# A change to a kernel

A Trainium2 kernel in raw Bass. Each change is traced through the code before it is run; then its result is given, and at the end why.

## The inputs

From the reference program:

~~~python
D_MODEL = 1024
BATCH = 1
SEQ = 256
DEPTH = 1
CTX_LEN = 256
GRID_W = 64
D_CONV = 1024
CONV_W = 3
N_Q_HEADS = 8
N_KV_HEADS = 2
HEAD_DIM = 128
GROUP = N_Q_HEADS // N_KV_HEADS
ROPE_THETA = 10000.0
D_FF = 2816
Q_BLOCK = 128
EPS = 1e-6
N_MOD = 9
Q_W = N_Q_HEADS * HEAD_DIM
KV_W = N_KV_HEADS * HEAD_DIM
PIECE_WIDTHS = (D_CONV, D_CONV, D_CONV, Q_W, KV_W, KV_W, 2 * D_MODEL)
D_IN = int(sum(PIECE_WIDTHS))
SPLITS = tuple(int(s) for s in np.cumsum(PIECE_WIDTHS)[:-1])
N_HEADS = 8
HEAD_DIM_2 = 64
N_KV = 2
GROUP_2 = N_HEADS // N_KV
ROT_DIM = HEAD_DIM_2 // 4
ROPE_THETA_2 = 500000.0
CMP_BLOCK = 32
CMP_STRIDE = 16
CMP_HIDDEN = 4 * HEAD_DIM_2
SEL_BLOCK = 64
SEL_TOPK = 16
WINDOW = 512
N_NSA_BRANCHES = 3
ATTN_WIDTH = N_HEADS * HEAD_DIM_2
KV_WIDTH = N_KV * HEAD_DIM_2
POOL_WIDTH = 512
POOL_WINDOWS = (2, 4, 8, 16)
POOL_GROUP = POOL_WIDTH // len(POOL_WINDOWS)
D_FF_2 = 4 * D_MODEL
IN_WIDTH = sum(IN_SIZES)
NEG_INF = -1e30
FORCE_SCORE = 1e4
def setup_inputs(seed=0):
    out = dict(first_inputs(seed))
    for name, value in second_inputs(seed + 1).items():
        if name != "x":
            out[name + "_2"] = value
    return out
def setup_inputs(seed=0):
    import zlib
    import numpy as np
    out = dict(_drawn_inputs(seed))
    spreads = {}
    factors = {'ctx': 5.715,
     'norm1_g': 3.085,
     'norm3_g': 3.623,
     'q_norm_g': 8.0,
     'k_norm_g': 8.0,
     'cmp_pe_k_2': 64.0,
     'cmp_pe_v_2': 8.0}
    for name, (base, spread) in spreads.items():
        noise = np.random.default_rng([zlib.crc32(name.encode()), seed]).standard_normal(out[name].shape)
        drawn = base * np.exp(spread * noise) if base else spread * noise
        out[name] = __import__('jax').numpy.asarray(drawn.astype(out[name].dtype))
    for name, factor in factors.items():
        out[name] = (out[name] * factor).astype(out[name].dtype)
    return out
~~~

## The kernel

This version passes the check below. Parts that the changes do not touch are left out, as marked.

~~~python
import itertools
from contextlib import ExitStack
import concourse.bass as bass
from concourse import mybir
F32 = mybir.dt.float32
F32R = mybir.dt.float32r
ACT = mybir.ActivationFunctionType
ALU = mybir.AluOpType
AX_X = mybir.AxisListType.X
ds = bass.ds
P = 128
D = 1024
KD = D // P
S = 256
CTX = 256
NB = S + CTX
TT = S // P
# ... lines 18 to 20 left out
SLABS = (8, 8, 6)
# ... lines 22 to 35 left out
MOD_ROWS = 32
# ... lines 37 to 45 left out
CB, CS = 32, 16
NC = (S - CB) // CS + 1
# ... lines 48 to 52 left out
SLABS2 = D_FF2 // (8 * P)
# ... lines 54 to 61 left out
V_C, V_N1, V_N2, V_N3, V_F1, V_MIX, V_MLP, V_F2 = 0, *(KD * i for i in range(2, 9))
# ... lines 63 to 76 left out
FIRST = {}
_n = 0
for _name, _units in STAGES:
    FIRST[_name] = _n
    _n += _units
UNITS = _n
SLOT = KD * 2 * P
HALF = SLOT // 2
LANDED = 16
SWAP_BANKS = (2, 3, 0, 3)
def program(nc, a, out):
    with ExitStack() as ctx:
        def sb(name, shape, dt=F32):
            return ctx.enter_context(nc.sbuf_tensor(name, shape, dt))
        def sem(name):
            return ctx.enter_context(nc.semaphore(name))
        raw = sb("raw", [P, 2, SLOT])
# ... lines 94 to 97 left out
        x_hi = sb("x_hi", [P, KD, NB], F32R)
        x_lo = sb("x_lo", [P, KD, NB], F32R)
        h_hi = sb("h_hi", [P, KD, NB], F32R)
        h_lo = sb("h_lo", [P, KD, NB], F32R)
        sq = sb("sq", [P, KD, NB])
        s1 = sb("s1", [P, 2, NB])
        t1 = sb("t1", [P, 2, NB])
# ... lines 105 to 109 left out
        gg = sb("gg", [P, KD])
# ... lines 111 to 141 left out
        ps_u = ctx.enter_context(nc.psum_tensor("ps_u", [P, 4, 512], F32))
# ... lines 143 to 182 left out
        r_ff = q_cur[:, 0, :]
# ... lines 184 to 191 left out
        def vcol(v, m):
            return vec[:, v + m:v + m + 1] if isinstance(m, int) else vec[:, ds(m + v, 1)]
# ... lines 194 to 203 left out
        h_ready = sem("w_hi_ready")
        l_ready = sem("w_lo_ready")
        halves_done = sem("halves_done")
        drained = sem("unit_drained")
# ... lines 208 to 223 left out
        xh_ready = sem("x_hi_ready")
        xl_ready = sem("x_lo_ready")
        x_scaled = sem("x_scaled")
        x_normed = sem("x_normed")
        mods_ready = sem("mods_ready")
        scale_ready = sem("scale_ready")
# ... lines 230 to 235 stand in the diff
        kstat_done = sem("kstat_done")
        kroot_done = sem("kroot_done")
        krecip_done = sem("krecip_done")
# ... lines 239 to 315 left out
        relu_done = sem("relu_done")
# ... lines 317 to 319 left out
        def _(sp):
            def load(pr, k, kcs):
                sp.wait_ge(l_ready, 4 * pr + (2 * k + 2))
                cols = slice(0, kcs * 2 * P)
# ... lines 324 to 374 left out
            for i in range(4):
                chunks = slice(2 * i, 2 * i + 2)
# ... lines 377 to 380 left out
        def _(pool):
            def sums(n, width):
                made = n if n < 3 else n - 1
# ... lines 384 to 399 left out
            def pool_group(i):
# ... lines 401 to 407 left out
                width, step = 1, 0
                bufs = (s1[:, 0, :], s1[:, 1, :])
                while width < w:
                    dst, lo = bufs[step % 2], 2 * width - 1
# ... lines 412 to 439 left out
        def _(act):
            act.dma_start(vec[:], a["vectors"]).then_inc(vec_landed, 16)
            act.dma_start(cst[:, 0:K_R1], a["consts"][:, 0:K_R1]).then_inc(ident_landed, 16)
            def split(pr, k, half):
                if half == 0:
                    act.wait_ge(raw_landed[k % 2], LANDED * pr + LANDED * (k // 2 + 1))
                act.wait_ge(halves_done, 4 * pr + (2 * k + half + 1))
                cols = slice(half * HALF, (half + 1) * HALF)
                act.activation(w_hi[:, k % 2, cols], raw[:, k % 2, cols], ACT.Copy).then_inc(h_ready, 1)
# ... lines 449 to 451 left out
            def done(pr, k):
                act.wait_ge(halves_done, 4 * pr + (2 * k + 6))
            def bank(k, t, n=S):
                return ps_u[:, 2 * (k % 2) + t, 0:n]
            act.wait_ge(vec_landed, 16)
            act.wait_ge(pad_ready, 1)
            for i in range(2):
                act.activation(sc_pad[:, :, i], vec[:, V_C + i * KD:V_C + (i + 1) * KD], ACT.Silu).then_inc(pad_ready, 1)
            def token_squares(half):
                for kc in range(4 * half, 4 * half + 4):
                    act.wait_ge(x_landed[half], 16)
                    act.activation(sq[:, kc, :], x[:, kc, :], ACT.Square).then_inc(sq_ready, 1)
            def prepare_root():
                act.activation(table[:], eps, ACT.Sqrt)
# ... lines 466 to 469 left out
            def norm_hi(i, n, shift):
                for kc in range(KD):
                    act.wait_ge(z_ready, 8 * i + kc + 1)
                    for s, cols in segs(n):
                        ins = act.activation(x_hi[:, kc, cols], sq[:, kc, cols], ACT.Identity,
                                             bias=mods[:, shift * KD + kc, s:s + 1])
                    ins.then_inc(xh_ready, 1)
            def squares(pr, k, m, n):
# ... lines 478 to 488 stand in the diff
                    act.activation(sq[:, m + t, 0:S], x[:, m + t, 0:S], ACT.Square).then_inc(sq_ready, 1)
            def out_step(pr, k0, i, n, last=True, more=True):
                if last and i == 1:
                    prepare_root()
                if last and i in (1, 2):
                    squares(pr, k0 + i - 1, 2 * i - 2, n)
                if last and i == 3:
                    squares(pr, k0 + 2, 4, n)
                    squares(pr, k0 + 3, 6, n)
                elif more:
                    splits(pr, k0 + i + 2)
# ... lines 500 to 502 left out
            prepare_root()
            roots(0, 4)
            splits(0, 0)
            act.wait_ge(mods_ready, 2)
            norm_hi(0, NB, 0)
# ... lines 508 to 514 stand in the diff
                            split(pr + p, k + j + 2, 0)
                            done(pr + p, k + j)
                            act.activation(s1[:, j, 0:n], bank(k + j, 0, n), ACT.Silu).then_inc(silu_done, 1)
                            act.wait_ge(prod_done, c + 2 * p + (j + 1))
# ... lines 519 to 536 stand in the diff
            split(0, FIRST["k"] + 1, 0)
            roots(1, 4)
            split(0, FIRST["k"] + 1, 1)
# ... lines 540 to 542 left out
            done(0, k)
            for t in range(HKV):
                act.activation(s1[:, t, :], bank(k, t, NB), ACT.Square).then_inc(k_squared, 1)
# ... lines 546 to 548 left out
            act.activation(root[:, 0:8], ps_a[:, 1, 8:16], ACT.Sqrt, bias=eps, scale=1.0 / HD).then_inc(kroot_done, 1)
            with act.Fori(0, 2) as p:
                for j in range(2):
# ... lines 552 to 554 left out
                    for t in range(2):
                        act.activation(q_sq[:, 4 * p + (2 * j + t), :], bank(k, t), ACT.Square).then_inc(q_squared, 1)
# ... lines 557 to 577 left out
            def head1(pr, i, first=False):
# ... lines 579 to 581 left out
                for qt in range(TT):
                    act.wait_ge(nb_ready, 2 * h + (qt + 1))
                    act.activation(probs[:, qt, :], ps_a[:, qt, :], ACT.Exp, bias=neg_top[:, qt:qt + 1],
                                   scale=q_scale[:, ds(2 * h + qt, 1)], accum_out=total[:, qt:qt + 1]).then_inc(exp_done, 1)
# ... lines 586 to 598 left out
            with act.Fori(0, 2) as p:
                for j in range(2):
                    k = FIRST["bg"] + j
                    split(p, k + 2, 0)
                    for t in range(2):
                        act.wait_ge(y_done, 4 * p + (2 * j + t + 1))
                        act.activation(h_hi[:, 4 * p + (2 * j + t), 0:S], t1[:, t, 0:S], ACT.Copy).then_inc(yh_done, 1)
                    split(p, k + 2, 1)
            head1_hi(HQ - 1)
            with act.Fori(0, 4) as p:
                for j in range(2):
# ... lines 610 to 612 left out
                    act.activation(x_hi[:, 2 * p + j, 0:S], t1[:, j, 0:S], ACT.Copy).then_inc(zh_done, 1)
                    split(p, k + 2, 1)
            for i in range(4):
                out_step(0, FIRST["wout"], i, S)
            split(0, FIRST["ffn2"] + 1, 0)
# ... lines 618 to 624 stand in the diff
            k = FIRST["kcvc"]
            def queries(g):
                done(0, k + 3 + g)
                for t in range(2):
                    for b in range(2):
                        ins = act.activation(q2[g * DH:(g + 1) * DH, 2 * t + b, :],
                                             ps_u[b * DH:(b + 1) * DH, 2 * ((k + 3 + g) % 2) + t, 0:S],
                                             ACT.Copy, scale=float(DH) ** -0.5)
                ins.then_inc(kv2_copied, 1)
            def hidden_parts(i):
                act.wait_ge(hid_done, i + 1)
                act.activation(hid_parts[:, i, :], ps_a[:, 0, i * CH:(i + 1) * CH], ACT.Copy).then_inc(parts_copied, 1)
# ... lines 637 to 644 left out
            act.activation(g_tok[:], ps_a[:, 1, 0:TT * 3 * H2].rearrange("p (t c) -> p t c", t=TT), ACT.Copy).then_inc(gt_ready, 1)
# ... lines 646 to 661 left out
            def queries_hi(r):
                act.wait_ge(rope2_done, 4 + r)
                for g in range(G2):
                    rows = slice(g * DH, (g + 1) * DH)
# ... lines 666 to 721 left out
            for i in range(4):
# ... lines 723 to 726 left out
                act.activation(h_hi[:, i, S:NB], mixed[:, i, :], ACT.Copy).then_inc(ph_done, 1)
            head_hi(7, 3, 1)
            def gate_sigmoids(u):
                act.wait_ge(drained, FIRST["gates2"] + 2 * u + 4)
                act.activation(gates2[:, 2 * u:2 * u + 2, :, :], gates2[:, 2 * u:2 * u + 2, :, :], ACT.Sigmoid).then_inc(g2_done, 1)
            gate_sigmoids(0)
            for u in range(4):
# ... lines 734 to 739 left out
                act.activation(x_hi[:, 2 * u:2 * u + 2, 0:S], t1[:, 0, :].rearrange("p (m n) -> p m n", m=2), ACT.Copy)\
                   .then_inc(zh_done, 1)
            for i in range(4):
                if i == 0:
# ... lines 744 to 767 stand in the diff
            dve.memset(ones[:], 1.0).then_inc(ones_ready, 1)
            dve.memset(u_pad[:], 0.0).then_inc(l_ready, 4)
            dve.memset(p_pad[:], 0.0).then_inc(drained, 2)
# ... lines 771 to 778 left out
            def split(pr, k, half):
                if half == 0:
                    dve.wait_ge(drained, 2 * pr + k)
                cols = slice(half * HALF, (half + 1) * HALF)
                dve.wait_ge(h_ready, 4 * pr + (2 * k + half + 1))
                dve.tensor_tensor(w_lo[:, k % 2, cols], raw[:, k % 2, cols], w_hi[:, k % 2, cols].bitcast(F32),
                                  ALU.subtract).then_inc(l_ready, 1)
# ... lines 786 to 788 left out
            def done(pr, k):
                dve.wait_ge(halves_done, 4 * pr + (2 * k + 6))
            def bank(k, t, n=S):
                return ps_u[:, 2 * (k % 2) + t, 0:n]
# ... lines 793 to 813 left out
            def modulation(c, chunk, b):
# ... lines 815 to 820 left out
                cols = slice(chunk * KD, (chunk + 1) * KD)
# ... lines 822 to 831 left out
            def spread(n, tiles):
                dve.wait_ge(root_done, n + 1)
                dve.reciprocal(rstd[:, 0:tiles], root[:, 0:tiles]).then_inc(recip_done, 1)
                dve.wait_ge(recip_done, n + 1)
# ... lines 836 to 842 stand in the diff
                        spread_cols = slice(at + cols.start, at + cols.stop)
                        ins = dve.scalar_tensor_tensor(sq[:, kc, cols], x[:, kc, cols], scale(kc, s), ps_a[:, 2, spread_cols],
                                                       ALU.mult, ALU.mult)
                    ins.then_inc(z_ready, 1)
                def lo(kc):
# ... lines 848 to 854 stand in the diff
                for kc in range(ahead):
                    z(kc)
                if between is not None:
                    between()
                for kc in range(KD):
                    if kc + ahead < KD:
                        z(kc + ahead)
                    lo(kc)
            def modulated(i, scale):
                return lambda kc, s: am[:, i, kc, s:s + 1]
            def plain(v):
                return lambda kc, s: vcol(v, kc)
            def add_out(pr, k, m, n, gate, b=None):
                done(pr, k)
                b = k if b is None else b
                for t in range(2):
                    for s, cols in segs(n):
                        if gate is None:
                            ins = dve.tensor_tensor(x[:, m + t, cols], bank(b, t, n)[:, cols], x[:, m + t, cols], ALU.add)
                        else:
# ... lines 875 to 897 stand in the diff
                    split(0, k + 2, 1)
            dve.wait_ge(vec_ready, 1)
# ... lines 900 to 908 left out
            def swiglu(base, count, n, i):
                def gate(m, s):
                    return gate_half[:, i, m, s:s + 1]
                def pair(pr, k, c, m, j):
                    split(pr, k + 2, 0)
                    dve.wait_ge(silu_done, c + 1)
                    dve.tensor_tensor(t1[:, j, 0:n], s1[:, j, 0:n], bank(k, 1, n), ALU.mult).then_inc(prod_done, 1)
# ... lines 916 to 928 stand in the diff
                        for u in range(chunks + 4):
                            if u < chunks:
                                pair(0, base + at + u, count + u, u, u % 2)
                            else:
                                if u == chunks and at == 0:
                                    dve.wait_ge(gate_ready, 1)
                                out_step(0, base + at + chunks, u - chunks, n, gate, chunks == SLABS[2])
                            if at + u < MOD_SUMMED:
                                mod_products(at + u)
                            c, late = divmod(at + u - 2, MOD_QUARTERS)
                            if late == MOD_QUARTERS - 1 and 0 <= c < MOD_SUMMED // MOD_QUARTERS:
                                modulation(2 + c, 2 + c, MOD_BANKS[c])
                                if c == 0:
                                    gates_of(0, 2)
                                if c == 2:
                                    scale_of(1, 4, V_N2)
                        at += chunks + 4
                        count += chunks
# ... lines 947 to 957 stand in the diff
            split(0, FIRST["k"] + 1, 0)
            spread(1, 4)
            split(0, FIRST["k"] + 1, 1)
            dve.wait_ge(scale_ready, 2)
            norm_lo(1, 1, NB, modulated(1, 4), 3)
# ... lines 963 to 970 left out
            for t in range(HKV):
                dve.wait_ge(k_squared, t + 1)
                ins = dve.tensor_scalar(k_all[:, t, :], bank(k, t, NB), vcol(V_KG, 0), None, ALU.mult)
                ins.then_inc(drained if t else k_gained, 1)
# ... lines 975 to 978 left out
            dve.tensor_copy(v_feat[:, 1, :], bank(k + 1, 1, NB)).then_inc(drained, 1)
# ... lines 980 to 1078 left out
            with dve.Fori(0, 2) as p:
                for j in range(2):
# ... lines 1081 to 1090 left out
                    ins.then_inc(drained, 1)
                    split(p, k + 2, 1)
            head1_lo(HQ - 1)
            with dve.Fori(0, 4) as p:
                for j in range(2):
# ... lines 1096 to 1099 left out
                    dve.tensor_tensor(t1[:, j, 0:S], g_conv[:, m, :], bank(k, 0), ALU.mult).then_inc(merge_terms, 1)
                    dve.tensor_tensor(t1[:, j, S:NB], g_attn[:, m, :], bank(k, 1), ALU.mult).then_inc(merge_terms, 1)
                    dve.wait_ge(merge_terms, 6 * p + (3 * j + 2))
                    dve.tensor_tensor(t1[:, j, 0:S], t1[:, j, 0:S], t1[:, j, S:NB], ALU.add).then_inc(merge_terms, 1)
                    dve.wait_ge(zh_done, m + 1)
                    dve.tensor_tensor(x_lo[:, m, 0:S], t1[:, j, 0:S], x_hi[:, m, 0:S].bitcast(F32), ALU.subtract)\
                       .then_inc(drained, 1)
                    split(p, k + 2, 1)
            for i in range(4):
                out_step(0, FIRST["wout"], i, S, lambda m, s: mods[:, 5 * KD + m, s:s + 1])
# ... lines 1110 to 1116 stand in the diff
                dve.memset(cmp_in[t][:, :, :, NC:NCP], 0.0)
            dve.wait_ge(stat_done, 4)
            dve.tensor_scalar(var[:], ps_a[:, 3, 0:2 * TT], 1.0 / D, None, ALU.mult).then_inc(var_steps, 1)
            dve.wait_ge(var_steps, 1)
            dve.tensor_scalar(var[:, 0:TT], var[:, 0:TT], EPS, None, ALU.add).then_inc(var_steps, 1)
# ... lines 1122 to 1133 left out
            for t in range(2):
                dve.tensor_tensor(bank(k, t), bank(k, t), r_mix, ALU.mult).then_inc(kv_scaled, 1)
            for t in range(2):
                dve.wait_ge(kv_scaled, t + 1)
                for g in range(G2):
                    for j in range(2):
                        rows = slice(j * DH, (j + 1) * DH)
# ... lines 1141 to 1157 left out
            def rope2(n, rows, bank_cols, cos, sin, dst=None):
# ... lines 1159 to 1161 left out
                width = rows.shape[-1]
# ... lines 1163 to 1172 left out
            def keys_lo():
                dve.wait_ge(k2_zeroed, 2)
                dve.wait_ge(k2_hi, 2 * G2)
                for g in range(G2):
                    rows = slice(g * DH, (g + 1) * DH)
                    dve.tensor_tensor(k2_st[rows, 1, g, :, :], kk2[rows, :].rearrange("p (b n) -> p b n", b=2),
                                      k2_st[rows, 0, g, :, :].bitcast(F32), ALU.subtract).then_inc(k2_stacked, 1)
            def cmp_keys_lo():
                dve.wait_ge(k2_hi, 4 * G2)
                for g in range(G2):
                    rows = slice(g * DH, (g + 1) * DH)
                    dve.tensor_tensor(kc_st[rows, 1, g, 0:NC], kc_r[rows, 1, :], kc_st[rows, 0, g, 0:NC].bitcast(F32), ALU.subtract)\
                       .then_inc(k2_stacked, 1)
            def queries_lo(r):
                dve.wait_ge(q2_hi, G2 * (r + 1))
                for g in range(G2):
                    rows, others = slice(g * DH, (g + 1) * DH), slice((1 - g) * DH, (2 - g) * DH)
# ... lines 1190 to 1209 left out
            last = CB - 1
# ... lines 1211 to 1223 left out
            def maxima(h, first):
# ... lines 1225 to 1228 left out
                hi = ps_a[:, 0, :].rearrange("p (b n) -> p b n", b=2)
# ... lines 1230 to 1259 left out
            def head_lo(h, r, g):
                dve.wait_ge(oh_ready, HQ + h + 1)
                rows = slice(g * DH, (g + 1) * DH)
                dve.tensor_tensor(h_lo[rows, r, 0:S], ps_a[rows, 2, 0:S], h_hi[rows, r, 0:S].bitcast(F32), ALU.subtract)\
                   .then_inc(o2_done, 1)
            def head(h, r, g, before, first=False):
# ... lines 1266 to 1277 left out
                dve.tensor_tensor(gates2[:, 2 * r + g, :, :], ps_u[:, 2 * (kg % 2):2 * (kg % 2) + 2, 0:S],
                                  r_mix.unsqueeze(1).broadcast_to([P, 2, S]), ALU.mult).then_inc(drained, 1)
# ... lines 1280 to 1292 left out
            for u in range(4):
                k, two = FIRST["merge2"] + u, slice(2 * u, 2 * u + 2)
                split(0, k + 2, 0)
                dve.wait_ge(g2_done, u + 1)
                done(0, k)
                for t in range(2):
                    dve.tensor_tensor(t1[:, t, :].rearrange("p (m n) -> p m n", m=2), gates2[:, two, t, :],
                                      bank(k, t, NB).rearrange("p (m n) -> p m n", m=2), ALU.mult).then_inc(merge_terms, 1)
                dve.wait_ge(merge_terms, 24 + 3 * u + 2)
# ... lines 1302 to 1336 stand in the diff
                dve.scalar_tensor_tensor(x[:, kc, 0:S], x[:, kc, 0:S], vcol(V_F2, kc), ps_a[:, 2, 0:S], ALU.mult, ALU.mult)\
                   .then_inc(x_normed, 1)
        @block.tensor
        def _(pe):
            def turn(dst, src, n=P):
                return pe.transpose(dst, src, ident[0:n, 0:n])
            def stat(n, tiles):
                made = n if n < 3 else n - 1
                for kc in (*range(SUMMED, KD), 0):
                    if kc == 0:
                        pe.wait_ge(sq_sums, (SUMMED - 1) * (made + 1))
# ... lines 1348 to 1353 left out
            def spread(n, tiles):
                pe.wait_ge(diag_done, n + 1)
                pe.matmul(ps_a[:, 2, 0:tiles * P], ones[:], t1[:, 0, 0:tiles * P], start=True, stop=True).then_inc(rb_done, 1)
# ... lines 1357 to 1359 left out
            def mod(u, b, quarter, slot, landed, free):
# ... lines 1361 to 1363 left out
                for kc in range(2):
                    for g in range(P // MOD_ROWS):
                        rows = slice(g * MOD_ROWS, (g + 1) * MOD_ROWS)
# ... lines 1367 to 1374 left out
            def mod_sum(c):
                pe.wait_ge(mod_added, 4 * MOD_QUARTERS * (c + 1))
                pe.wait_ge(mod_turned, c if c >= 3 else 2)
                for v in range(2):
                    for g in range(P // MOD_ROWS):
                        rows = slice(g * MOD_ROWS, (g + 1) * MOD_ROWS)
# ... lines 1381 to 1387 stand in the diff
                for i in range(kcs):
                    if i in (0, 4):
                        pe.wait_ge(l_ready, 4 * pr + (2 * k + 5 + i // 4))
                    part, kc = divmod(i, span)
                    if ready is not None and part == 0:
                        ready(kc)
                    for t in range(2):
# ... lines 1395 to 1403 stand in the diff
            def from_x(n):
# ... lines 1405 to 1410 stand in the diff
            def normed(i):
                return lambda kc: pe.wait_ge(xl_ready, 8 * i + kc + 1)
            def drained_at(pr, k, per=1, step=1):
                return lambda kc: pe.wait_ge(drained, 2 * pr + (k + step * (kc // per) + 3))
            def swiglu(base, i, n):
# ... lines 1416 to 1424 stand in the diff
                            if o < chunks:
                                unit(0, base + k + o, from_x(n), n, ready=normed(i))
                            else:
                                unit(0, base + k + o, from_h(n), n, chunks, ready=drained_at(0, base + k) if o == chunks else None)
                            c, behind = divmod(k + o - 1, MOD_QUARTERS)
                            if behind == MOD_QUARTERS - 1 and c < MOD_SUMMED // MOD_QUARTERS:
                                mod_sum(c)
                            if k + o == MOD_SUMMED + 2:
                                late(MOD_SUMMED)
                else:
                    with pe.Fori(0, 2) as s:
                        slab(s, s * 6, base, SLABS[0])
                    slab(2, 0, base + 24, SLABS[2])
# ... lines 1438 to 1474 left out
            for t in range(HKV):
                for c in range(4):
                    at = 8 + 4 * t + c
# ... lines 1478 to 1497 left out
            def q_stat(i):
                pe.wait_ge(q_squared, 2 * i + 2)
                for h in range(2 * i, 2 * i + 2):
                    for t in range(TT):
                        at = 16 + TT * h + t
# ... lines 1503 to 1598 left out
            def hidden(i):
                pe.wait_ge(cmp_landed[i], 32)
                if i == 0:
                    pe.wait_ge(cmp_ready, 1)
                else:
                    pe.wait_ge(drained, k + 3)
                    pe.wait_ge(parts_copied, 1)
                for l in range(CS):
                    part = slice(l % 4 * G2 * NCP, (l % 4 + 1) * G2 * NCP)
                    ins = pe.matmul(ps_a[part, 0, i * CH:(i + 1) * CH], cmp_in[i][:, l, :, :].rearrange("p g c -> p (g c)"),
                                    cmp_w[i][:, l // 8, (l % 8) * CH:(l % 8 + 1) * CH], start=(l < 4), stop=(l >= CS - 4))
                ins.then_inc(hid_done, 1)
# ... lines 1611 to 1660 left out
            def scores(h, g, first=False):
# ... lines 1662 to 1668 left out
                hi = ps_a[:, 0, :].rearrange("p (b n) -> p b n", b=2)
# ... lines 1670 to 1724 left out
                pe.wait_ge(pl_done, kc + 1)
            with pe.Fori(0, 2) as p:
                for j in range(2):
# ... lines 1728 to 1752 stand in the diff
            spread(5, 2)
def constants():
    import numpy as np
# ... lines 1756 to 1759 left out
    for ax in range(2):
        for i in range(n):
            lo, hi = ax * 2 * n + i, ax * 2 * n + n + i
# ... lines 1763 to 1766 left out
    for ax, pos in enumerate((tok // 64, tok % 64)):
        ang = (pos.astype(f)[:, None] * inv).astype(f).T
        for half in range(2):
            rows = slice(ax * 2 * n + half * n, ax * 2 * n + (half + 1) * n)
# ... lines 1771 to 1776 left out
    for g in range(G2):
        for i in range(rot // 2):
            lo, hi = g * DH + i, g * DH + rot // 2 + i
# ... lines 1780 to 1784 left out
    last = np.arange(NC) * CS + CB - 1
# ... lines 1786 to 1796 left out
def lay_out(i):
    import numpy as np
    f = np.float32
    def rows(w, kc0=0, kcs=KD):
# ... lines 1801 to 1804 left out
    unit = iter(range(UNITS))
# ... lines 1806 to 1808 left out
    def wide(w, col, kc0=0, kcs=KD):
        tiles = rows(w, kc0, kcs)[:, :, col:col + 2 * P]
        put(tiles[:, :, :P], tiles[:, :, P:])
    def pair(w0, col0, w1, col1):
        put(rows(w0)[:, :, col0:col0 + P], rows(w1)[:, :, col1:col1 + P])
    def swiglu(w_in, w_out):
        for s, chunks in enumerate(SLABS):
            for c in range(chunks):
                col = (8 * s + c) * P
                pair(w_in, col, w_in, col + D_FF)
            for o in range(4):
                wide(w_out, o * 2 * P, 8 * s, chunks)
# ... lines 1821 to 1841 left out
    for m in range(0, KD, 2):
        cols = [slice((m + j) * P, (m + j + 1) * P) for j in range(2)]
# ... lines 1844 to 1879 left out
~~~

## The check

Each version is built for the chip and then run in the instruction-level simulator with its race detector on. The run must end, and the outputs must be finite and agree with the reference within bounds. A version can fail by a data race, a semaphore race, a deadlock, NaN or inf, wrong values, a read of memory that it has not written, or a refusal by the build. The simulator fills memory that was never written with NaN and refuses most reads of bytes that still belong to an earlier tile.

## Change 1, to the kernel above

~~~diff
--- before.py
+++ after.py
@@ -230,6 +230,9 @@
         gate_ready = sem("gate_ready")
         silu_done = sem("silu_done")
         prod_done = sem("prod_done")
+        lo_copied = sem("pair_lo_half_copied")
+        halves_summed = sem("pair_halves_summed")
+        out_summed = sem("out_halves_summed")
         hh_done = sem("h_hi_done")
         k_squared = sem("k_squared")
         k_gained = sem("k_gained")
@@ -478,11 +481,11 @@
                 act.wait_ge(drained, 2 * pr + (k + 3))
                 for t in range(2):
                     act.activation(sq[:, m + t, 0:n], x[:, m + t, 0:n], ACT.Square).then_inc(sq_ready, 1)
-            def out_parts(k, m, gain):
+            def out_parts(k, m, dst, gain):
                 split(0, k + 2, 1)
                 act.wait_ge(drained, k + 3)
                 for t in range(2):
-                    act.activation(x_hi[:, m + t, S:NB], x[:, m + t, 0:S], ACT.Identity, scale=gain(m + t)).then_inc(xh_ready, 1)
+                    act.activation(dst[:, m + t, :], x[:, m + t, 0:S], ACT.Identity, scale=gain(m + t)).then_inc(xh_ready, 1)
                 if m < KD - 2:
                     split(0, k + 3, 0)
                 for t in range(2):
@@ -508,7 +511,13 @@
             act.dma_start(cst[:, K_R1:K_END], a["consts"][:, K_R1:K_END]).then_inc(cst_landed, 16)
             act.dma_start(late_w[:], a["late"]).then_inc(late, 16)
             splits(0, 1)
-            def swiglu(base, count, n, mixed_next):
+            def copy_lo(pr, k, j):
+                done(pr, k)
+                b = 2 * (k % 2)
+                act.activation(s1[:, j, :].rearrange("p (t n) -> p t n", t=2), ps_u[:, b:b + 2, S:NB], ACT.Copy).then_inc(lo_copied, 1)
+            def split_ahead(pr, k):
+                split(pr, k + 3, 0)
+            def swiglu(base, count, n):
                 def slab(pr, k, c, chunks, last):
                     with act.Fori(0, chunks // 2) as p:
                         for j in range(2):
@@ -519,18 +528,33 @@
                             act.activation(h_hi[:, 2 * p + j, 0:n], t1[:, j, 0:n], ACT.Copy).then_inc(hh_done, 1)
                             split(pr + p, k + j + 2, 1)
                     for i in range(4):
-                        if last and mixed_next:
-                            if i == 0:
-                                split(0, k + chunks + 2, 0)
-                            if i == 1:
-                                prepare_root()
-                            out_parts(k + chunks + i, 2 * i, lambda m: gg[:, m:m + 1])
-                        else:
-                            out_step(pr, k + chunks, i, n, last)
+                        out_step(pr, k + chunks, i, n, last)
                 with act.Fori(0, 2) as s:
                     slab(s * 6, base, s * 8 + count, SLABS[0], False)
                 slab(0, base + 24, count + 16, SLABS[2], True)
-            swiglu(FIRST["ffn1"], 0, NB, False)
+            def swiglu_wide(base, count):
+                def hidden(pr, k, c, chunks):
+                    with act.Fori(0, chunks // 2) as p:
+                        for j in range(2):
+                            copy_lo(pr + p, k + j, j)
+                            split(pr + p, k + j + 2, 1)
+                            act.wait_ge(halves_summed, c - count + 2 * p + (j + 1))
+                            act.activation(s1[:, j, 0:S], s1[:, j, 0:S], ACT.Silu).then_inc(silu_done, 1)
+                            act.wait_ge(prod_done, c + 2 * p + (j + 1))
+                            act.activation(h_hi[:, 2 * p + j, 0:S], t1[:, j, 0:S], ACT.Copy).then_inc(hh_done, 1)
+                            split_ahead(pr + p, k + j)
+                split(0, base + 2, 0)
+                with act.Fori(0, 2) as s:
+                    hidden(s * 6, base, s * 8 + count, SLABS[0])
+                    for i in range(4):
+                        split(s * 6, base + SLABS[0] + i + 2, 1)
+                        split_ahead(s * 6, base + SLABS[0] + i)
+                hidden(0, base + 24, count + 16, SLABS[2])
+                for i in range(4):
+                    if i == 1:
+                        prepare_root()
+                    out_parts(base + 24 + SLABS[2] + i, 2 * i, x_hi[:, :, S:NB], lambda m: gg[:, m:m + 1])
+            swiglu(FIRST["ffn1"], 0, NB)
             act.wait_ge(cst_landed, 16)
             act.wait_ge(late, 16)
             act.activation(wg_hi[:], wg, ACT.Copy).then_inc(wg_done, 1)
@@ -618,7 +642,7 @@
             roots(2, 2)
             split(0, FIRST["ffn2"] + 1, 1)
             norm_hi(2, S, 6)
-            swiglu(FIRST["ffn2"], 22, S, True)
+            swiglu_wide(FIRST["ffn2"], 22)
             splits(0, FIRST["kcvc"] + 2)
             act.wait_ge(var_steps, 3)
             act.activation(root[:, 0:4], var[:], ACT.Sqrt).then_inc(root_done, 1)
@@ -744,24 +768,36 @@
                     split(0, FIRST["wout2"] + 2, 0)
                 if i == 1:
                     prepare_root()
-                out_parts(FIRST["wout2"] + i, 2 * i, lambda m: vcol(V_MLP, m))
+                out_parts(FIRST["wout2"] + i, 2 * i, x_lo[:, :, 0:S], lambda m: vcol(V_MLP, m))
             roots(4, 2)
             def relu2(pr, k, c, last):
                 with act.Fori(0, 2) as p:
                     for j in range(2):
-                        split(pr + p, k + j + 2, 0)
-                        for t in range(2):
-                            act.wait_ge(relu_done, c - 44 + 4 * p + (2 * j + t + 1))
-                            act.activation(t1[:, t, 0:S], s1[:, t, 0:S], ACT.Square).then_inc(prod_done, 1)
-                        for t in range(2):
-                            act.wait_ge(prod_done, c + 4 * p + (2 * j + t + 1))
-                            act.activation(h_hi[:, 4 * p + (2 * j + t), 0:S], t1[:, t, 0:S], ACT.Copy).then_inc(hh_done, 1)
+                        copy_lo(pr + p, k + j, j)
                         split(pr + p, k + j + 2, 1)
+                        act.wait_ge(relu_done, c - 44 + 2 * p + (j + 1))
+                        act.activation(t1[:, j, :], s1[:, j, :], ACT.Square).then_inc(prod_done, 1)
+                        act.wait_ge(prod_done, c + 2 * p + (j + 1))
+                        act.activation(h_hi[:, ds(4 * p + 2 * j, 2), 0:S], t1[:, j, :].rearrange("p (m n) -> p m n", m=2), ACT.Copy)\
+                           .then_inc(hh_done, 1)
+                        split_ahead(pr + p, k + j)
                 for i in range(4):
-                    out_step(pr, k + 4, i, S, last, not (last and i >= 2))
+                    if last:
+                        if i == 1:
+                            prepare_root()
+                        for o in {1: (0,), 2: (1,), 3: (2, 3)}.get(i, ()):
+                            squares(pr, k + 4 + o, 2 * o, S)
+                        if i < 2:
+                            split(pr, k + 4 + i + 2, 1)
+                        if i < 1:
+                            split_ahead(pr, k + 4 + i)
+                    else:
+                        split(pr, k + 4 + i + 2, 1)
+                        split_ahead(pr, k + 4 + i)
+            split(0, FIRST["ff"] + 2, 0)
             with act.Fori(0, SLABS2 - 1) as s:
-                relu2(s * 4, FIRST["ff"], s * 8 + 44, False)
-            relu2(0, FIRST["ff"] + 8 * (SLABS2 - 1), 44 + 8 * (SLABS2 - 1), True)
+                relu2(s * 4, FIRST["ff"], s * 4 + 44, False)
+            relu2(0, FIRST["ff"] + 8 * (SLABS2 - 1), 44 + 4 * (SLABS2 - 1), True)
             roots(5, 2)
         @block.vector
         def _(dve):
@@ -836,7 +872,7 @@
                 for t in range(tiles):
                     ins = dve.tensor_scalar(t1[:, 0, t * P:(t + 1) * P], ident, rstd[:, t:t + 1], None, ALU.mult)
                 ins.then_inc(diag_done, 1)
-            def norm_lo(n, i, width, scale, shift, at=0, between=None):
+            def norm_lo(n, i, width, scale, shift, at=0, between=None, beside=False):
                 dve.wait_ge(rb_done, n + 1)
                 def z(kc):
                     for s, cols in segs(width):
@@ -848,7 +884,8 @@
                     dve.wait_ge(xh_ready, 8 * i + kc + 1)
                     for s, cols in segs(width):
                         hi = x_hi[:, kc, cols].bitcast(F32)
-                        ins = dve.scalar_tensor_tensor(x_lo[:, kc, cols], sq[:, kc, cols],
+                        dst = x_hi[:, kc, S:NB] if beside else x_lo[:, kc, cols]
+                        ins = dve.scalar_tensor_tensor(dst, sq[:, kc, cols],
                                                        mods[:, shift * KD + kc, s:s + 1], hi, ALU.add, ALU.subtract)
                     ins.then_inc(xl_ready, 1)
                 ahead = 1 if between is None else KD
@@ -875,23 +912,42 @@
                             ins = dve.scalar_tensor_tensor(x[:, m + t, cols], bank(b, t, n)[:, cols], gate(m + t, s),
                                                            x[:, m + t, cols], ALU.mult, ALU.add)
                 ins.then_inc(drained, 1)
-            def out_step(pr, k0, i, n, gate, last=True, more=True):
+            def sum_halves(k, j, c):
+                b = 2 * (k % 2)
+                both = s1[:, j, :].rearrange("p (t n) -> p t n", t=2)
+                dve.wait_ge(lo_copied, c)
+                dve.tensor_tensor(both, ps_u[:, b:b + 2, 0:S], both, ALU.add).then_inc(halves_summed, 1)
+            def add_halves(pr, k, m, gate, made):
+                done(pr, k)
+                for half in (1, 0):
+                    for t in range(2):
+                        if half == 0:
+                            dve.wait_ge(out_summed, 2 * made + (t + 1))
+                        ins = dve.scalar_tensor_tensor(x[:, m + t, 0:S], bank(k, t, NB)[:, half * S:(half + 1) * S],
+                                                       1.0 if gate is None else gate(m + t, 0), x[:, m + t, 0:S], ALU.mult, ALU.add)
+                        if half:
+                            ins.then_inc(out_summed, 1)
+                ins.then_inc(drained, 1)
+            def out_step(pr, k0, i, n, gate, last=True, more=True, made=None):
                 hurry = last and more and i >= 2
                 if more and not (hurry and i == 3):
                     split(pr, k0 + i + 2, 0)
-                add_out(pr, k0 + i, 2 * i, n, gate)
+                if made is not None:
+                    add_halves(pr, k0 + i, 2 * i, gate, made + i)
+                else:
+                    add_out(pr, k0 + i, 2 * i, n, gate)
                 if hurry and i == 3:
                     split(pr, k0 + i + 1, 1)
                 if more and not hurry:
                     split(pr, k0 + i + 2, 1)
-            def out_parts(n, k, m, gate, gain):
+            def out_parts(n, k, m, gate, dst, hi, gain):
                 add_out(0, k, m, S, gate)
                 if m < KD - 2:
                     split(0, k + 2, 1)
                 for t in range(2):
                     dve.wait_ge(xh_ready, 8 * n + m + t + 1)
-                    dve.scalar_tensor_tensor(x_lo[:, m + t, S:NB], x[:, m + t, 0:S], gain(m + t),
-                                             x_hi[:, m + t, S:NB].bitcast(F32), ALU.mult, ALU.subtract).then_inc(xl_ready, 1)
+                    dve.scalar_tensor_tensor(dst[:, m + t, :], x[:, m + t, 0:S], gain(m + t),
+                                             hi[:, m + t, :].bitcast(F32), ALU.mult, ALU.subtract).then_inc(xl_ready, 1)
                 if m < KD - 2:
                     split(0, k + 3, 0)
                 else:
@@ -916,13 +972,21 @@
                     dve.wait_ge(hh_done, c + 1)
                     dve.tensor_tensor(h_lo[:, m, 0:n], t1[:, j, 0:n], h_hi[:, m, 0:n].bitcast(F32), ALU.subtract).then_inc(drained, 1)
                     split(pr, k + 2, 1)
+                def pair_wide(pr, k, c, m, j):
+                    sum_halves(k, j, c - 21)
+                    split(pr, k + 2, 0)
+                    dve.wait_ge(silu_done, c + 1)
+                    dve.tensor_tensor(t1[:, j, 0:S], s1[:, j, 0:S], s1[:, j, S:NB], ALU.mult).then_inc(prod_done, 1)
+                    dve.wait_ge(hh_done, c + 1)
+                    dve.tensor_tensor(h_hi[:, m, S:NB], t1[:, j, 0:S], h_hi[:, m, 0:S].bitcast(F32), ALU.subtract).then_inc(drained, 1)
+                    split(pr, k + 2, 1)
                 def pairs(pr, k, c, count):
                     with dve.Fori(0, count // 2) as p:
                         for j in range(2):
-                            pair(pr + p, k + j, c + 2 * p + j, 2 * p + j, j)
-                def outs(pr, k):
+                            pair_wide(pr + p, k + j, c + 2 * p + j, 2 * p + j, j)
+                def outs(pr, k, made):
                     for o in range(4):
-                        out_step(pr, k, o, n, gate, False)
+                        out_step(pr, k, o, n, gate, False, made=made)
                 if n == NB:
                     at = 0
                     for chunks in SLABS:
@@ -947,11 +1011,11 @@
                 else:
                     with dve.Fori(0, 2) as s:
                         pairs(s * 6, base, s * 8 + count, SLABS[0])
-                        outs(s * 6, base + 8)
+                        outs(s * 6, base + 8, s * 4)
                     pairs(0, base + 24, count + 16, SLABS[2])
                     split(0, base + 24 + SLABS[2] + 2, 0)
                     for o in range(4):
-                        out_parts(3, base + 24 + SLABS[2] + o, 2 * o, gate, lambda m: gg[:, m:m + 1])
+                        out_parts(3, base + 24 + SLABS[2] + o, 2 * o, gate, x_lo[:, :, S:NB], x_hi[:, :, S:NB], lambda m: gg[:, m:m + 1])
             swiglu(FIRST["ffn1"], 0, NB, 0)
             dve.wait_ge(wg_done, 1)
             dve.tensor_tensor(wg_lo[:], wg, wg_hi[:].bitcast(F32), ALU.subtract).then_inc(wg_ready, 1)
@@ -1110,7 +1174,7 @@
             split(0, FIRST["ffn2"] + 1, 0)
             spread(2, 2)
             split(0, FIRST["ffn2"] + 1, 1)
-            norm_lo(2, 2, S, modulated(2, 7), 6)
+            norm_lo(2, 2, S, modulated(2, 7), 6, beside=True)
             swiglu(FIRST["ffn2"], 22, S, 1)
             splits(0, FIRST["kcvc"] + 2)
             for t in range(2):
@@ -1302,35 +1366,36 @@
                 dve.tensor_tensor(t1[:, 0, :], t1[:, 0, :], t1[:, 1, :], ALU.add).then_inc(merge_terms, 1)
                 split(0, k + 2, 1)
                 dve.wait_ge(zh_done, KD + u + 1)
-                dve.tensor_tensor(x_lo[:, two, 0:S], t1[:, 0, :].rearrange("p (m n) -> p m n", m=2),
+                dve.tensor_tensor(x_hi[:, two, S:NB], t1[:, 0, :].rearrange("p (m n) -> p m n", m=2),
                                   x_hi[:, two, 0:S].bitcast(F32), ALU.subtract).then_inc(drained, 1)
             dve.wait_ge(x_scaled, 1)
             for i in range(4):
                 if i == 0:
                     split(0, FIRST["wout2"] + 2, 0)
-                out_parts(4, FIRST["wout2"] + i, 2 * i, None, lambda m: vcol(V_MLP, m))
+                out_parts(4, FIRST["wout2"] + i, 2 * i, None, x_lo[:, :, S:NB], x_lo[:, :, 0:S], lambda m: vcol(V_MLP, m))
             spread(4, 2)
             dve.wait_ge(rb_done, 5)
             dve.tensor_copy(r_ff, ps_a[:, 2, 0:S]).then_inc(r_ready, 1)
             dve.wait_ge(r_ready, 1)
-            def relu2(pr, k, c, last):
+            r_both = r_ff.unsqueeze(1).broadcast_to([P, 2, S])
+            def relu2(pr, k, c, last, made):
                 with dve.Fori(0, 2) as p:
                     for j in range(2):
+                        sum_halves(k + j, j, c - 22 + 2 * p + (j + 1))
+                        both = s1[:, j, :].rearrange("p (t n) -> p t n", t=2)
+                        dve.wait_ge(halves_summed, c - 22 + 2 * p + (j + 1))
+                        dve.scalar_tensor_tensor(both, both, 0.0, r_both, ALU.max, ALU.mult).then_inc(relu_done, 1)
                         split(pr + p, k + j + 2, 0)
-                        done(pr + p, k + j)
-                        for t in range(2):
-                            dve.scalar_tensor_tensor(s1[:, t, 0:S], bank(k + j, t), 0.0, r_ff, ALU.max, ALU.mult).then_inc(relu_done, 1)
-                        for t in range(2):
-                            m = 4 * p + (2 * j + t)
-                            dve.wait_ge(hh_done, c + m + 1)
-                            ins = dve.tensor_tensor(h_lo[:, m, 0:S], t1[:, t, 0:S], h_hi[:, m, 0:S].bitcast(F32), ALU.subtract)
-                        ins.then_inc(drained, 1)
+                        two = ds(4 * p + 2 * j, 2)
+                        dve.wait_ge(hh_done, c + 2 * p + (j + 1))
+                        dve.tensor_tensor(h_hi[:, two, S:NB], t1[:, j, :].rearrange("p (m n) -> p m n", m=2),
+                                          h_hi[:, two, 0:S].bitcast(F32), ALU.subtract).then_inc(drained, 1)
                         split(pr + p, k + j + 2, 1)
                 for i in range(4):
-                    out_step(pr, k + 4, i, S, None, last, not (last and i >= 2))
+                    out_step(pr, k + 4, i, S, None, last, not (last and i >= 2), made=None if last and i == 3 else made)
             with dve.Fori(0, SLABS2 - 1) as s:
-                relu2(s * 4, FIRST["ff"], s * 8 + 44, False)
-            relu2(0, FIRST["ff"] + 8 * (SLABS2 - 1), 44 + 8 * (SLABS2 - 1), True)
+                relu2(s * 4, FIRST["ff"], s * 4 + 44, False, s * 4 + 8)
+            relu2(0, FIRST["ff"] + 8 * (SLABS2 - 1), 44 + 4 * (SLABS2 - 1), True, 4 * (SLABS2 - 1) + 8)
             spread(5, 2)
             dve.wait_ge(rb_done, 6)
             for kc in range(KD):
@@ -1381,7 +1446,7 @@
                         ins = pe.matmul(ps_a[rows, MOD_BANKS[c], 0:MOD_COLS], one_col[:, v, :],
                                         mod_sums[:, c % 2, v, g * MOD_COLS:(g + 1) * MOD_COLS], start=(v == 0), stop=(v == 1))
                 ins.then_inc(mod_summed, 1)
-            def unit(pr, k, operand, n=S, kcs=KD, ready=None, b=None, lag=2, parts=1):
+            def unit(pr, k, operand, n=S, kcs=KD, ready=None, b=None, lag=2, parts=1, wide=False):
                 pe.wait_ge(drained, 2 * pr + (k + 3 - lag))
                 b = k % 2 if b is None else b
                 span = kcs // parts
@@ -1395,9 +1460,13 @@
                         dst = ps_u[:, 2 * b + t, part * n:(part + 1) * n]
                         lo = i * 2 * P + t * P
                         wh, wl = w_hi[:, k % 2, lo:lo + P], w_lo[:, k % 2, lo:lo + P]
-                        xh, xl = operand(kc, t)
-                        pe.matmul(dst, wh, xh, start=(kc == 0), stop=False)
-                        pe.matmul(dst, wh, xl, start=False, stop=False)
+                        if wide:
+                            xh, both = operand(kc)
+                            pe.matmul(ps_u[:, 2 * b + t, :], wh, both, start=(kc == 0), stop=False)
+                        else:
+                            xh, xl = operand(kc, t)
+                            pe.matmul(dst, wh, xh, start=(kc == 0), stop=False)
+                            pe.matmul(dst, wh, xl, start=False, stop=False)
                         ins = pe.matmul(dst, wl, xh, start=False, stop=(kc == span - 1))
                     if i in (3, kcs - 1):
                         ins.then_inc(halves_done, 1)
@@ -1405,6 +1474,10 @@
                 return lambda kc, t: (x_hi[:, kc, 0:n], x_lo[:, kc, 0:n])
             def from_h(n):
                 return lambda kc, t: (h_hi[:, kc, 0:n], h_lo[:, kc, 0:n])
+            def beside(rows):
+                return lambda kc: (rows[:, kc, 0:S], rows[:, kc, :])
+            def apart(rows):
+                return lambda kc, t: (rows[:, kc, 0:S], rows[:, kc, S:NB])
             def both_h(kc, t):
                 cols = slice(t * S, (t + 1) * S)
                 return h_hi[:, kc, cols], h_lo[:, kc, cols]
@@ -1416,9 +1489,13 @@
                 def slab(s, pr, k, chunks):
                     with pe.Fori(0, chunks // 2) as p:
                         for j in range(2):
-                            unit(pr + p, k + j, from_x(n), n, ready=normed(i))
+                            unit(pr + p, k + j, beside(x_hi), ready=normed(i), wide=True)
                     for o in range(4):
-                        unit(pr, k + chunks + o, from_h(n), n, chunks, ready=drained_at(pr, k) if o == 0 else None)
+                        ready = drained_at(pr, k) if o == 0 else None
+                        if chunks == SLABS[2]:
+                            unit(pr, k + chunks + o, apart(h_hi), S, chunks, ready=ready)
+                        else:
+                            unit(pr, k + chunks + o, beside(h_hi), S, chunks, ready=ready, wide=True)
                 if n == NB:
                     for k, chunks in ((0, SLABS[0]), (12, SLABS[1]), (24, SLABS[2])):
                         for o in range(chunks + 4):
@@ -1728,25 +1805,32 @@
                     unit(p, FIRST["merge2"] + j, both_h, ready=rows_done, parts=2)
             with pe.Fori(0, 2) as p:
                 for j in range(2):
-                    unit(p, FIRST["wout2"] + j, from_x(S), ready=drained_at(0, FIRST["merge2"], 2))
+                    unit(p, FIRST["wout2"] + j, apart(x_hi), ready=drained_at(0, FIRST["merge2"], 2))
             def spread_within(kc):
                 if kc == 2:
                     spread(4, 2)
             def ff_outs(pr):
                 with pe.Fori(0, 2) as p:
                     for j in range(2):
-                        unit(pr + p, FIRST["ff"] + 4 + j, from_h(S), ready=drained_at(pr, FIRST["ff"], 2))
-            unit(0, FIRST["ff"], mix_in, ready=normed(4))
+                        unit(pr + p, FIRST["ff"] + 4 + j, beside(h_hi), ready=drained_at(pr, FIRST["ff"], 2), wide=True)
+            ff_in = beside(x_lo)
+            unit(0, FIRST["ff"], ff_in, ready=normed(4), wide=True)
             stat(4, 2)
-            unit(0, FIRST["ff"] + 1, mix_in, ready=spread_within)
+            unit(0, FIRST["ff"] + 1, ff_in, ready=spread_within, wide=True)
             for j in range(2, 4):
-                unit(0, FIRST["ff"] + j, mix_in)
+                unit(0, FIRST["ff"] + j, ff_in, wide=True)
             ff_outs(0)
-            with pe.Fori(1, SLABS2) as s:
+            with pe.Fori(1, SLABS2 - 1) as s:
                 with pe.Fori(0, 2) as p:
                     for j in range(2):
-                        unit(s * 4 + p, FIRST["ff"] + j, mix_in)
+                        unit(s * 4 + p, FIRST["ff"] + j, ff_in, wide=True)
                 ff_outs(s * 4)
+            end = FIRST["ff"] + 8 * (SLABS2 - 1)
+            for j in range(4):
+                unit(0, end + j, ff_in, wide=True)
+            for j in range(3):
+                unit(0, end + 4 + j, beside(h_hi), ready=drained_at(0, end, 2), wide=True)
+            unit(0, end + 7, apart(h_hi))
             keep_busy(2)
             stat(5, 2)
             keep_busy(2)
~~~

### Trace

1. Hunks in order.
- Semaphores `lo_copied`, `halves_summed`, `out_summed` are added.
- ACT `out_parts` takes a `dst`. `copy_lo` and `split_ahead` are new. `swiglu` keeps ffn1, and `swiglu_wide` serves ffn2.
- ACT wout2 writes `x_lo[:, :, 0:S]`. `relu2` works on two chunks per instruction, with counts of 4 per slab instead of 8.
- DVE `norm_lo` gains `beside`, which puts low parts in `x_hi[..., S:NB]`. `sum_halves`, `add_halves` and `pair_wide` are new. `out_parts` takes `dst` and `hi`.
- DVE merge2 puts its low parts in `x_hi[..., S:NB]`, and `relu2` is rewritten.
- PE `unit` gains `wide`. `beside` and `apart` are new operands. The ffn2, wout2 and ff units use them, and the last ff slab is peeled.

2. Wide arithmetic. `pe.matmul(ps_u[:, 2 * b + t, :], wh, both, start=(kc == 0)...)` streams 512 columns, exactly one 2 KiB bank. Columns 0:256 get wh·xh and 256:512 get wh·xl. Then `wl, xh` adds into `dst`, which is 0:256 because n=S and part=0. Does the second matmul accumulate? The first, with start set, cleared the bank and set the bits over all 512 columns, so it adds. No matmul carries `stop=True` on 256:512; the Trainium skill's PSUM page says the last flag has no observable effect, so the data there is complete. The halves must be summed by the reader.

3. Do reader and writer agree unit by unit?
- ffn2 hidden units are wide, and `sum_halves` adds 0:S to the copied S:NB.
- ffn2 outs of slabs 0 and 1 are wide and use `add_halves`. Slab 2 is `apart` with `add_out`, which reads 0:S.
- ff outs are wide with `made` given. Only `last and i == 3` gives `None`, and PE runs `unit(0, end + 7, apart(h_hi))` there.
- wout2 is `apart` with `add_out`.
All match.

4. PSUM sharing. ACT reads S:NB of the two banks after `done(pr, k)`, and DVE reads 0:S of the same banks only after `lo_copied`. There is thus no ACT/DVE overlap. Unit k+2 reuses the banks after `pe.wait_ge(drained, ... k + 1)`, which is unit k-2's drain as seen from k. DVE's drain follows its own PSUM read and the ACT copy. `tensor_tensor` has one PSUM input, which is legal.

5. Counts, ffn2. For s=0, p=0, j=0: c=22, `sum_halves` waits lo_copied 1, ACT waits halves_summed 22-22+1=1, silu_done 23, prod_done 23, hh_done 23. ffn1 left 22 on each of the last three. Middle s=1, p=0, j=0: c=30, lo_copied 9. Last: c=43, lo_copied 22, prod_done 44.

6. Counts, ff. For s=0 c=44: lo_copied 44-22+1=23, halves_summed 23, relu_done 1, prod_done 45, hh_done 45, each incremented once per unit. s=1: c=48, lo_copied 27. The last slab has c=56 and its last unit waits prod_done 60. `SLABS2` is 4, so 16 units: consistent.
`out_summed`: ffn2 made is 0..7 with two increments each, reaching 16. ff starts at 8, waiting 17 and 18; the last slab starts at 20, waiting 41 and 42 first. Consistent.

7. Split order on ACT, ffn2. Unit base+1 is fully split before. Then `split(0, base + 2, 0)`. Unit base does (base+2,1) and (base+3,0), and unit base+7 ends with (base+10,0). Outs i=0 do (base+10,1),(base+11,0), and i=3 does (base+13,1),(base+14,0). Slab 1 starts with (base+14,1). After slab 1: (base+26,0), met by unit base+24's (base+26,1). Unit base+29 does (base+32,0), and `out_parts` does (base+32,1),(base+33,0), ending with (base+35,1). `splits(0, kcvc+2)` follows at base+36. Nothing is skipped or doubled.

8. Could `split_ahead` deadlock? (k+3,0) waits for the first half of unit k+1. That unit needs drained k-1 and the low splits of k+1. DVE finishes both while handling unit k-1, and the ACT copies for them precede. DVE `split(k+2,0)` needs ACT's (k+2,0), issued at the end of unit k-1. DVE `split(k+2,1)` needs (k+2,1), which ACT issues before waiting on `halves_summed`. No cycle.

9. ff boundaries. wout2's i=3 does (ff+1,1), then `roots(4, 2)`, then (ff+2,0). The root needs `stat(4, 2)` after unit ff, whose inputs are `normed(4)`. Unit ff+1 waits inside `spread_within` for the DVE diagonal, which follows the roots: no dependence on ff+2's weights. Slab ends: i=3 leaves (ff+9,1),(ff+10,0). Last slab: i=0 does (end+6,1),(end+7,0), and i=1 does `squares` of end+4 then (end+7,1). DVE drains end+4 before it needs (end+7,1). It closes.

10. DVE hazards. In `relu2` the in-place max waits `halves_summed` on its own sum. The product in `pair_wide` reads s1 only after `silu_done`, which ACT gives after `halves_summed`. `add_halves` waits `out_summed` for each t before the second add. Before the next slab touches the same x columns, `split` waits on `drained`.

11. s1, t1 reuse. ACT overwrites `s1[:, j]` two units later; it has waited `prod_done`, so DVE's product (ffn2) or its own Square (ff) is over. `t1[:, j]` was last read by DVE before drained k-2, which orders PE unit k and hence ACT. `spread(4)` reads `t1[:, 0]`, but `relu_done` comes after DVE's `rb_done` wait.

12. Do the new homes overwrite live data? `x_hi[..., S:NB]` in ffn2 holds the norm's low parts. ACT `out_parts` overwrites it after `drained, k + 3` of the last slab's outs, later on PE than every hidden unit. In merge2 the DVE write follows `done(0, k)` of a merge2 unit; the printed mix_in users precede that on PE, but the kcvc-to-gates2 lines are left out. `h_hi[..., S:NB]` holds pooled values read by `both_h` in merge2; ff writes come after unit ff. A new slab's h_hi writes follow unit k's completion, after the previous outs, and matmuls complete in order.

13. `x_lo[..., 0:S]` gets hi from ACT and S:NB gets lo from DVE, `hi=x_lo[:, :, 0:S]`; `ff_in = beside(x_lo)` reads both, guarded at unit ff by `normed(4)`. The old merge2 low parts no longer live there, and wout2 reads `apart(x_hi)`. No unwritten bytes are read.

14. Forecast. No fault was found. The riskiest new access is ACT and DVE reading the two halves of one bank, closed by `dve.wait_ge(lo_copied, c)`. Left-out aliases and the missing stop flag on the upper half remain small doubts. The version should pass.

Verdict before the run: it passes the check (chance of passing: 87 in 100).

### Result

The version passed the check.

## Why change 1 passed

A near version failed with a data race:

~~~text
RaceCondition: Single-core race (core 0)
READ(raw) without proper synchronization with prior op WRITE(raw) that updates raw_landed1 to 1056, but this READ only waited on raw_landed1 >= 1040. The prior op is SDMA packets on HWDGE queue of SP (qSPDynamicHW) engines 0,1,2,3,4,5,6,7,8,9,10,11,12,13,14,15 (#173 on engine 0).
Prior Instruction I-413 :  SP DMACopy out=[dt.float32@raw_set+2048:[[4096, 128], [1, 2048]], R64[SP_bcreg0_lo:SP_bcreg0_hi]] in=[dt.float32@in_stream_set:R[SP_tmp_411][[2048, 128], [1, 2048]], R64[SP_bcreg0_lo:SP_bcreg0_hi]] queue=qSPDynamicHW mode=Copy oob_is_err=True cce_op=AluOpType.bypass single_packet=False ant_dge_precooked=True  update:S[raw_landed1]+=16
[cut]
~~~

From that version to this one:

~~~diff
--- before.py
+++ after.py
@@ -795,4 +795,5 @@
                         split(pr, k + 4 + i + 2, 1)
                         split_ahead(pr, k + 4 + i)
+            split(0, FIRST["ff"] + 2, 0)
             with act.Fori(0, SLABS2 - 1) as s:
                 relu2(s * 4, FIRST["ff"], s * 4 + 44, False)
~~~

The easiest place to break is the hand-over of the weight halves on ACT where the ff stage begins. In `split`, only `if half == 0:` waits on `raw_landed[k % 2]`; half 1 relies on the half-0 call having been made earlier for the same unit. The new `split_ahead` makes the half-0 call for unit k+3 at the end of unit k, and the first `split` call in the new `relu2`, after `copy_lo`, is `split(pr + p, k + j + 2, 1)`. So half 0 of ff+2 needs a call in front of the loop: `split(0, FIRST["ff"] + 2, 0)`. The line `split(0, base + 2, 0)` does the same job in `swiglu_wide`.

The near version lacks that one line. Its message reports a READ of `raw` that waited on `raw_landed1 >= 1040` while the load raises it to 1056. By `LANDED * (k // 2 + 1)` in odd slots, those are units 129 and 131: the reader held only the landing two units back. The reading instruction is cut off; it is likely ACT's half-1 copy for ff+2, since `STAGES` is not printed. The rule comes from the code and the message: a read of `raw` must be ordered after that unit's own landing.

On a chip. No chip run of this version is shown, and a pass in the simulator leaves that open.

The trace in hindsight. The forecast was right. Step 9 decided it: after wout2's "(ff+1,1)" and `roots(4, 2)` it places "(ff+2,0)", the call missing in the near version. Step 7 does the same count for ffn2. One clause of step 12 is false: the only printed uses of `mix_in` are the ff lines that the diff removes, and on PE those stand after merge2, so no printed user precedes the merge2 write. Recounted: ff's first `lo_copied` wait is 44-22+1 = 23, the last `prod_done` wait is 56+4 = 60, and the last slab's first `out_summed` waits are 41 and 42. The trace never said that only half 0 waits on `raw_landed`, and it named bank sharing as the riskiest access instead. Step 12 rested partly on left-out lines between kcvc and gates2. The pass settles that doubt and the missing `stop` for the simulator only.

To carry over. When a two-part buffer hand-over is shifted to run further ahead, list every (unit, half) call across the loop's entry, slab boundaries and exit. Check that the half carrying the landing wait comes first for each unit.
